# Output projection's last quadrant split over two PSUM banks, with the routing and gather matmuls after it reordered on the tensor engine

A Trainium2 kernel in raw Bass, reviewed for correctness before it was run.

## The reference

~~~python
import jax, jax.numpy as jnp
from jax import lax
import numpy as np
D_MODEL = 1024
BATCH = 1
SEQ = 256
DEPTH = 1
D_MIX = D_MODEL
HEAD_DIM = 64
MLSTM_HEADS = (D_MIX // 2) // HEAD_DIM
MOBA_HEADS = (D_MIX // 2) // HEAD_DIM
MLSTM_WIDTH = MLSTM_HEADS * HEAD_DIM
MOBA_WIDTH = MOBA_HEADS * HEAD_DIM
MLSTM_CHUNK = 128
CONV_WIDTH = 4
MOBA_BLOCK = 256
MOBA_TOPK = 3
MOBA_Q_CHUNK = 64
N_EXPERTS = 32
TOP_K = 4
D_FF = D_MODEL
SWIGLU_LIMIT = 7.0
SWIGLU_ALPHA = 1.702
PLE_DIM = 256
RMS_EPS = 1e-6
PROJ_COLS = 4 * MLSTM_WIDTH + 2 * MLSTM_HEADS + 3 * MOBA_WIDTH
kernel_name = "hymba_mlstm_moba_moe_block"
def rmsnorm(x, g):
    xf = x.astype(jnp.float32)
    y = xf * lax.rsqrt(jnp.mean(xf * xf, axis=-1, keepdims=True) + RMS_EPS)
    return (y * g.astype(jnp.float32)).astype(x.dtype)
def alibi_slopes(n_heads):
    return jnp.exp2(-8.0 * jnp.arange(1, n_heads + 1, dtype=jnp.float32) / n_heads)
def causal_conv_silu(u, w, b):
    K = w.shape[0]
    S = u.shape[1]
    up = jnp.pad(u, ((0, 0), (K - 1, 0), (0, 0)))
    y = b + up[:, 0:S] * w[0]
    for j in range(1, K):
        y = y + up[:, j:j + S] * w[j]
    return jax.nn.silu(y)
def mlstm_chunkwise(q, k, v, i_pre, f_pre):
    B, H, S, Dh = q.shape
    L = MLSTM_CHUNK
    NC = S // L
    lf = jax.nn.log_sigmoid(f_pre.astype(jnp.float32))
    def to_chunks(a):
        a = a.astype(jnp.float32)
        return jnp.moveaxis(a.reshape(a.shape[:2] + (NC, L) + a.shape[3:]), 2, 0)
    xs = (to_chunks(q), to_chunks(k), to_chunks(v), to_chunks(i_pre), to_chunks(lf))
    causal = jnp.tril(jnp.ones((L, L), dtype=bool))
    def step(carry, inp):
        C, n, m = carry
        q_, k_, v_, i_, f_ = inp
        b = jnp.cumsum(f_, axis=-1)
        logD = b[..., :, None] - b[..., None, :] + i_[..., None, :]
        logD = jnp.where(causal, logD, -jnp.inf)
        inter = b + m[..., None]
        m_t = jnp.maximum(inter, jnp.max(logD, axis=-1))
        Dm = jnp.exp(logD - m_t[..., None])
        sc_inter = jnp.exp(inter - m_t)
        s = jnp.einsum('bhtd,bhsd->bhts', q_, k_) * Dm
        num = jnp.einsum('bhts,bhsd->bhtd', s, v_) + sc_inter[..., None] * jnp.einsum('bhvk,bhtk->bhtv', C, q_)
        den = jnp.sum(s, axis=-1) + sc_inter * jnp.einsum('bhk,bhtk->bht', n, q_)
        h = num / jnp.maximum(jnp.abs(den), jnp.exp(-m_t))[..., None]
        bL = b[..., -1]
        logw = bL[..., None] - b + i_
        m_new = jnp.maximum(bL + m, jnp.max(logw, axis=-1))
        w = jnp.exp(logw - m_new[..., None])
        decay = jnp.exp(bL + m - m_new)
        C_new = decay[..., None, None] * C + jnp.einsum('bhs,bhsv,bhsk->bhvk', w, v_, k_)
        n_new = decay[..., None] * n + jnp.einsum('bhs,bhsk->bhk', w, k_)
        return (C_new, n_new, m_new), h
    init = (jnp.zeros((B, H, Dh, Dh), jnp.float32), jnp.zeros((B, H, Dh), jnp.float32),
            jnp.zeros((B, H), jnp.float32))
    _, hs = lax.scan(step, init, xs)
    return jnp.moveaxis(hs, 0, 2).reshape(B, H, S, Dh)
def moba_attention(q, k, v):
    B, H, S, Dh = q.shape
    BS = MOBA_BLOCK
    Qc = MOBA_Q_CHUNK
    S_pad = -(-S // BS) * BS
    q = q.astype(jnp.float32)
    pad = ((0, 0), (0, 0), (0, S_pad - S), (0, 0))
    k = jnp.pad(k.astype(jnp.float32), pad)
    v = jnp.pad(v.astype(jnp.float32), pad)
    NB = S_pad // BS
    n_sel = min(MOBA_TOPK, NB)
    kb = k.reshape(B, H, NB, BS, Dh)
    vb = v.reshape(B, H, NB, BS, Dh)
    kmean = jnp.mean(kb, axis=3)
    slopes = alibi_slopes(H)
    blk_ids = jnp.arange(NB)
    in_blk = jnp.arange(BS)
    gather = jax.vmap(jax.vmap(lambda blocks, idx: blocks[idx]))
    def one_chunk(c):
        t0 = c * Qc
        qc = lax.dynamic_slice_in_dim(q, t0, Qc, axis=2)
        pos_q = t0 + jnp.arange(Qc)
        own = t0 // BS
        gate = jnp.einsum('bhqd,bhnd->bhqn', qc, kmean)
        gate = jnp.where(blk_ids < own, gate, -jnp.inf)
        _, sel = lax.top_k(gate, n_sel)
        sel_valid = sel < own
        ks = gather(kb, sel)
        vs = gather(vb, sel)
        s_sel = jnp.einsum('bhqd,bhqjkd->bhqjk', qc, ks)
        pos_sel = sel[..., None] * BS + in_blk
        dist_sel = (pos_q[:, None, None] - pos_sel).astype(jnp.float32)
        s_sel = s_sel - slopes[:, None, None, None] * dist_sel
        s_sel = jnp.where(sel_valid[..., None], s_sel, -jnp.inf)
        k_own = lax.dynamic_index_in_dim(kb, own, axis=2, keepdims=False)
        v_own = lax.dynamic_index_in_dim(vb, own, axis=2, keepdims=False)
        s_own = jnp.einsum('bhqd,bhkd->bhqk', qc, k_own)
        dist_own = pos_q[:, None] - (own * BS + in_blk)[None, :]
        s_own = s_own - slopes[:, None, None] * dist_own.astype(jnp.float32)
        s_own = jnp.where(dist_own >= 0, s_own, -jnp.inf)
        scores = jnp.concatenate([s_sel.reshape(B, H, Qc, n_sel * BS), s_own], axis=-1)
        probs = jax.nn.softmax(scores, axis=-1)
        p_sel = probs[..., :n_sel * BS].reshape(B, H, Qc, n_sel, BS)
        p_own = probs[..., n_sel * BS:]
        return (jnp.einsum('bhqjk,bhqjkd->bhqd', p_sel, vs)
                + jnp.einsum('bhqk,bhkd->bhqd', p_own, v_own))
    outs = lax.map(one_chunk, jnp.arange(S // Qc))
    return jnp.moveaxis(outs, 0, 2).reshape(B, H, S, Dh)
def moe_ffn(h, w_router, b_router, w_gu, b_gu, w_dn, b_dn):
    B, S, D = h.shape
    t = h.reshape(B * S, D)
    logits = (t @ w_router + b_router).astype(jnp.float32)
    top_vals, top_idx = lax.top_k(logits, TOP_K)
    wts = jax.nn.softmax(top_vals, axis=-1)
    gates = jnp.sum(jax.nn.one_hot(top_idx, N_EXPERTS, dtype=jnp.float32) * wts[..., None], axis=1)
    y = jnp.zeros((B * S, D), jnp.float32)
    for e in range(N_EXPERTS):
        hu = t @ w_gu[e] + b_gu[e]
        glu = jnp.minimum(hu[:, :D_FF], SWIGLU_LIMIT)
        lin = jnp.clip(hu[:, D_FF:], -SWIGLU_LIMIT, SWIGLU_LIMIT)
        act = glu * jax.nn.sigmoid(SWIGLU_ALPHA * glu) * (lin + 1.0)
        y = y + gates[:, e:e + 1] * (act @ w_dn[e] + b_dn[e])
    return y.reshape(B, S, D)
def setup_inputs(seed: int = 0) -> dict:
    key = jax.random.key(seed)
    ks = jax.random.split(key, 24)
    L = DEPTH
    def nrm(k, shape, scale):
        return jax.random.normal(k, shape, jnp.float32) * scale
    return {
        "x": nrm(ks[0], (BATCH, SEQ, D_MODEL), 1.0),
        "p": nrm(ks[1], (DEPTH, BATCH, SEQ, PLE_DIM), 1.0),
        "mix_norm_g": 1.0 + nrm(ks[2], (L, D_MODEL), 0.02),
        "w_in": nrm(ks[3], (L, D_MODEL, PROJ_COLS), D_MODEL ** -0.5),
        "conv_w": nrm(ks[4], (L, CONV_WIDTH, 2 * MLSTM_WIDTH), CONV_WIDTH ** -0.5),
        "conv_b": nrm(ks[5], (L, 2 * MLSTM_WIDTH), 0.02),
        "igate_b": nrm(ks[6], (L, MLSTM_HEADS), 0.1),
        "fgate_b": jnp.linspace(3.0, 6.0, MLSTM_HEADS, dtype=jnp.float32) + nrm(ks[7], (L, MLSTM_HEADS), 0.1),
        "mlstm_head_g": 1.0 + nrm(ks[8], (L, MLSTM_HEADS, HEAD_DIM), 0.02),
        "q_norm_g": 1.0 + nrm(ks[9], (L, HEAD_DIM), 0.02),
        "k_norm_g": 1.0 + nrm(ks[10], (L, HEAD_DIM), 0.02),
        "w_out": nrm(ks[11], (L, D_MIX, D_MODEL), D_MIX ** -0.5),
        "ffn_norm_g": 1.0 + nrm(ks[12], (L, D_MODEL), 0.02),
        "w_router": nrm(ks[13], (L, D_MODEL, N_EXPERTS), D_MODEL ** -0.5),
        "b_router": nrm(ks[14], (L, N_EXPERTS), 0.01),
        "w_gate_up": nrm(ks[15], (L, N_EXPERTS, D_MODEL, 2 * D_FF), D_MODEL ** -0.5),
        "b_gate_up": nrm(ks[16], (L, N_EXPERTS, 2 * D_FF), 0.02),
        "w_down": nrm(ks[17], (L, N_EXPERTS, D_FF, D_MODEL), D_FF ** -0.5),
        "b_down": nrm(ks[18], (L, N_EXPERTS, D_MODEL), 0.02),
        "ple_norm_g": 1.0 + nrm(ks[19], (L, D_MODEL), 0.02),
        "w_ple_gate": nrm(ks[20], (L, D_MODEL, D_MODEL), D_MODEL ** -0.5),
        "w_ple_proj": nrm(ks[21], (L, PLE_DIM, D_MODEL), PLE_DIM ** -0.5),
    }
def reference(x, p, mix_norm_g, w_in, conv_w, conv_b, igate_b, fgate_b, mlstm_head_g,
              q_norm_g, k_norm_g, w_out, ffn_norm_g, w_router, b_router, w_gate_up,
              b_gate_up, w_down, b_down, ple_norm_g, w_ple_gate, w_ple_proj):
    B, S, _ = x.shape
    Wm, Hm, Wb, Hb = MLSTM_WIDTH, MLSTM_HEADS, MOBA_WIDTH, MOBA_HEADS
    splits = [2 * Wm, 3 * Wm, 4 * Wm, 4 * Wm + Hm, 4 * Wm + 2 * Hm,
              4 * Wm + 2 * Hm + Wb, 4 * Wm + 2 * Hm + 2 * Wb]
    def heads(a, n):
        return a.reshape(B, S, n, HEAD_DIM).transpose(0, 2, 1, 3)
    scale = HEAD_DIM ** -0.5
    for l in range(DEPTH):
        h = rmsnorm(x, mix_norm_g[l])
        u = h @ w_in[l]
        ml_qk, ml_v, ml_o, ml_i, ml_f, mb_q, mb_k, mb_v = jnp.split(u, splits, axis=-1)
        ml_qk = causal_conv_silu(ml_qk, conv_w[l], conv_b[l])
        q_m = heads(ml_qk[..., :Wm], Hm) * scale
        k_m = heads(ml_qk[..., Wm:], Hm)
        v_m = heads(ml_v, Hm)
        i_pre = (ml_i + igate_b[l]).transpose(0, 2, 1)
        f_pre = (ml_f + fgate_b[l]).transpose(0, 2, 1)
        h_m = mlstm_chunkwise(q_m, k_m, v_m, i_pre, f_pre)
        h_m = rmsnorm(h_m, mlstm_head_g[l][:, None, :])
        h_m = h_m.transpose(0, 2, 1, 3).reshape(B, S, Wm) * jax.nn.sigmoid(ml_o.astype(jnp.float32))
        q_b = rmsnorm(heads(mb_q, Hb), q_norm_g[l]) * scale
        k_b = rmsnorm(heads(mb_k, Hb), k_norm_g[l])
        v_b = heads(mb_v, Hb)
        h_b = moba_attention(q_b, k_b, v_b).transpose(0, 2, 1, 3).reshape(B, S, Wb)
        mix = jnp.concatenate([h_m, h_b], axis=-1).astype(x.dtype) @ w_out[l]
        x = x + mix.astype(x.dtype)
        y = moe_ffn(rmsnorm(x, ffn_norm_g[l]), w_router[l], b_router[l], w_gate_up[l],
                    b_gate_up[l], w_down[l], b_down[l])
        x = x + y.astype(x.dtype)
        g = jax.nn.sigmoid((rmsnorm(x, ple_norm_g[l]) @ w_ple_gate[l]).astype(jnp.float32))
        x = x + (g * (p[l] @ w_ple_proj[l]).astype(jnp.float32)).astype(x.dtype)
    return x
_drawn_inputs = setup_inputs
def setup_inputs(seed=0):
    import zlib
    import numpy as np
    out = dict(_drawn_inputs(seed))
    spreads = {}
    factors = {'igate_b': 64.0,
     'q_norm_g': 4.822,
     'b_gate_up': 5.928,
     'b_down': 6.833,
     'ple_norm_g': 46.166}
    for name, (base, spread) in spreads.items():
        noise = np.random.default_rng([zlib.crc32(name.encode()), seed]).standard_normal(out[name].shape)
        drawn = base * np.exp(spread * noise) if base else spread * noise
        out[name] = __import__('jax').numpy.asarray(drawn.astype(out[name].dtype))
    for name, factor in factors.items():
        out[name] = (out[name] * factor).astype(out[name].dtype)
    return out
~~~

## The kernel before

This version failed with a data race:

~~~text
PsumBankConflict: PSUM bank conflict (core 0): DVE READ(hu) and the earlier PE WRITE(hu) both use PSUM bank 3, partitions 0-31, and nothing orders them: the earlier instruction is PE instruction #385 and engine DVE is only synchronized with PE instructions through #377. Two engines may not access one 2048-byte PSUM bank within the same 32-partition quadrant at the same time, reads included and whether or not their bytes overlap (here partitions 0-127 on PE and 0-127 on DVE): the bank is one single-ported RAM per partition and the hardware does not arbitrate. On trn2 the NEFF runs to completion and NRT reports TRAINIUM_NC_ERROR_TYPE_PSUM_COLLISION (NRT_EXEC_COMPLETED_WITH_ERR, code 1004), a colliding read can return corrupted data and a colliding Activation or DVE write is mostly dropped; measured for every pairing of a PE write, an Activation read or write and a DVE read or write in one block, clean across quadrants and across banks. Order the two with a semaphore wait, or put them on different banks. (neuron-cc's scheduler fences such pairs, in a pass concourse does not run; Tile serializes the accesses to each PSUM bank.)
Prior Instruction I-1872 :  PE Matmult out=[dt.float32@hu_set+1792:[[2048, 128], [1, 256]]] in=[dt.float32@ring_set+12032:[[40960, 128], [1, 256]], dt.float32@ring_set+33664:[[40960, 128], [1, 128]]] start_tensor_calc=False stop_tensor_calc=True tile_size=(128, 128) tile_position=(0, 0)  update:S[chunk_done]++1
[cut]
~~~

Parts that the change does not touch are left out, as marked.

~~~python
from contextlib import ExitStack
import concourse.bass as bass
from concourse import mybir
F32 = mybir.dt.float32
I32 = mybir.dt.int32
U32 = mybir.dt.uint32
ALU = mybir.AluOpType
ACT = mybir.ActivationFunctionType
AX = mybir.AxisListType
P = 128
EPS = 1e-6
LIMIT = 7.0
ALPHA = 1.702
TOP_K = 4
MASKED = -1.0e30
RING = 10
SLOTS = 64
def hybrid_layer(nc, x, p, mix_norm_g, w_in, conv_w, conv_b, igate_b, fgate_b, mlstm_head_g, q_norm_g,
                 k_norm_g, w_out, ffn_norm_g, w_router, b_router, w_gate_up, b_gate_up, w_down, b_down,
                 ple_norm_g, w_ple_gate, w_ple_proj, out):
    S, D = x.shape[1:]
    H, DH = mlstm_head_g.shape[1:]
    E = w_router.shape[2]
    PLE = p.shape[3]
    K = D // P
    TT = S // P
    W = H * DH
    CONV = conv_w.shape[1]
    PAIRS = E // 2
    NB = 512
    HALVES = D // NB
    IG = 4 * W
    MB = IG + 2 * H
    SECTIONS = [MB, MB + W, MB + 2 * W, 0, W, 2 * W, 3 * W]
    CHUNK_QK, CHUNK_WO_B, CHUNK_WO_A = 3, 7, 8
    J_NORM, J_VB, J_QK, J_V, J_O = 0, 4, 6, 14, 16
    JOB_CHUNK = [0, 0, 1, 1, 2, 2, 3, 3, 3, 3, 4, 4, 4, 4, 5, 5, 6, 6]
    JOBS = len(JOB_CHUNK)
    MOE0 = 9
    PRE_SLOT = [0, 1, 2, 3, 4, 5, 0, 1, 2]
    MOE_SLOT = [3, 4, 5, 6, 0, 1, 7, 9, 2, 8]
    LATE = 16 * 7
    GATE_STEPS = 10
    POST = 7
    CONSTS = 13
    PER_PAIR = 12
    PER_PASS = PER_PAIR * PAIRS
    PLE_PAIR = 12
    NEXT_PAIR = 13
    PLE_AT = PER_PAIR * PLE_PAIR + 5
    POSITIONS = PER_PASS + 1
    FINALS = 2
    TRI = P + S
    ROWS = 10
    QUADS = TT * HALVES
    ROUNDS = PAIRS + 1
# ... lines 57 to 59 left out
    STREAM = UP0 + UP1[0:1] + DOWN0 + UP1[1:4] + DOWN1
    LAST_STREAM = UP0 + UP1 + DOWN0 + DOWN1
    CHUNKS = [(pair,) + part for pair in range(PAIRS) for part in (LAST_STREAM if pair == PAIRS - 1 else STREAM)]
    assert len(CHUNKS) == PER_PASS
    AT = CHUNKS[:PLE_AT] + [None] + CHUNKS[PLE_AT:]
    HALVED = [RING, POSITIONS - 1]
    SLOT_OF = []
# ... lines 67 to 75 left out
    with ctx:
        def sb(name, shape, dt=F32):
            return ctx.enter_context(nc.sbuf_tensor(name, shape, dt))
        def sem(name):
            return ctx.enter_context(nc.semaphore(name))
        hu = ctx.enter_context(nc.psum_tensor("hu", [P, 4, NB], F32))
        po = ctx.enter_context(nc.psum_tensor("po", [P, 2, NB], F32))
        aux = ctx.enter_context(nc.psum_tensor("aux", [P, 2, NB], F32))
# ... lines 84 to 114 left out
        CONST_SLOT = 9
# ... lines 116 to 123 left out
        VX = TT * H * (DH + 1)
# ... lines 125 to 293 left out
        out_dst = out[0].rearrange("(t p) d -> p t d", p=P)
        def slot(n, width, parts):
            return ring[:, PRE_SLOT[n], 0:parts * width].rearrange("p (k n) -> p k n", n=width)
        def wait_chunk(eng, n):
# ... lines 298 to 307 left out
        def wait_part(eng, ps, pair, kind, e, part):
            eng.wait_ge(chunk_done, ps * PER_PASS + (MOE0 + CHUNKS.index((pair, kind, e, part)) + 1))
        def wait_released(eng, ps, m):
            if AT[m] is None:
                eng.wait_ge(ple_ready, ps * QUADS + QUADS)
            else:
                eng.wait_ge(chunk_done, ps * PER_PASS + (MOE0 + CHUNKS.index(AT[m]) + 1))
        def occupant(m):
            return max(i for i in range(min(m, POSITIONS)) if SLOT_OF[i] == SLOT_OF[m])
        def wait_final_chunk(eng, npass, c):
            slot_c = SLOT_OF[POSITIONS + c]
            in_pass = SLOT_OF[:POSITIONS].count(slot_c)
            eng.wait_ge(ring_full[slot_c], npass * (16 * in_pass) + 16 * (PRE_SLOT.count(slot_c) + 1))
        def final_slot(c, width, parts):
            return ring[:, SLOT_OF[POSITIONS + c], 0:parts * width].rearrange("p (k n) -> p k n", n=width)
        def last_of_chunk(j):
            return j + 1 == JOBS or JOB_CHUNK[j + 1] != JOB_CHUNK[j]
        def done_job(j, ins):
            ins.then_inc(chunk_done if last_of_chunk(j) else job_ps, 1)
        def wait_job(eng, j):
            if last_of_chunk(j):
                eng.wait_ge(chunk_done, JOB_CHUNK[j] + 1)
            else:
                eng.wait_ge(job_ps, sum(not last_of_chunk(i) for i in range(j + 1)))
        def selections(pair):
            return pair + 1 + (pair >= NEXT_PAIR)
        def gathers(pair):
            return 2 + 2 * selections(pair - 1) if pair else 2
        QUAD_BANKS = [hu[:, 2, :], hu[:, 3, :], po[:, 0, :], po[:, 1, :]]
        X3_BANKS = [po[:, 1, :], hu[:, 0, :], hu[:, 2, :], hu[:, 3, :]]
        LAST_BANKS = [aux[:, 0, :], aux[:, 1, :], hu[:, 1, :], po[:, 0, :]]
        FIN = [(0, 0, NB), (1, 0, NB), (2, 0, NB), (3, 0, NB // 2), (3, NB // 2, NB)]
        def fin_bank(q, lo, hi):
            return (po[:, 1, :] if lo else LAST_BANKS[q])[:, lo:hi]
        def quad(buf, q):
            return buf[:, q // HALVES, (q % HALVES) * NB:(q % HALVES + 1) * NB]
        negm_d = nc.dram_tensor("negm_scratch", (H, S), F32).ap()
        block = ctx.enter_context(nc.Block())
        @block.sync
        def _(sp):
            for tt in range(TT):
                sp.dma_start(xt[:, tt, :], x_src[:, tt, :]).then_inc(x_loaded[tt], 16)
            def load(n, dst, src):
                if n >= 6:
                    sp.wait_ge(chunk_done, n - 6 + 1)
                sp.dma_start(dst, src).then_inc(ring_full[PRE_SLOT[n]], 16)
            sp.dma_start(slot(0, NB, K)[:, 0:4, :], w_in_k[:, 0:4, SECTIONS[0]:SECTIONS[0] + NB]).then_inc(first_loaded, 16)
            load(0, slot(0, NB, K)[:, 4:K, :], w_in_k[:, 4:K, SECTIONS[0]:SECTIONS[0] + NB])
            sp.wait_ge(zero_ready, 2)
            sp.dma_start(w_if[:, :, 0:2 * H], w_in_k[:, :, IG:IG + 2 * H]).then_inc(small_loaded, 16)
            for n in range(1, len(SECTIONS)):
                load(n, slot(n, NB, K), w_in_k[:, :, SECTIONS[n]:SECTIONS[n] + NB])
                if n == 5:
                    sp.dma_start(pt_in[:], p_src).then_inc(late_loaded, 16)
                    sp.dma_start(g_head[:], mlstm_head_g[0].rearrange("h d -> (h d)")
                                 .rearrange("(o n) -> o n", o=1).to_broadcast([P, W])).then_inc(late_loaded, 16)
                    sp.dma_start(g_perm[:], ffn_norm_g[0].rearrange("(q k) -> q k", k=K)).then_inc(late_loaded, 16)
                    sp.dma_start(brb[:], b_router.to_broadcast([P, E])).then_inc(late_loaded, 16)
            load(CHUNK_WO_B, slot(CHUNK_WO_B, D, 4), w_out_k[:, 4:8, :])
# ... lines 367 to 407 left out
            FREED = [4, 5, 6, 7, 7, 8]
            for m in range(RING):
                if m < len(FREED):
                    sp.wait_ge(chunk_done, FREED[m])
                elif MOE_SLOT[m] in (7, CONST_SLOT):
                    sp.wait_ge(hm_ready, 2)
                elif MOE_SLOT[m] == 2:
                    sp.wait_ge(chunk_done, MOE0)
                else:
                    sp.wait_ge(lpart_ps, TT)
# ... lines 418 to 432 left out
            for i, (q, lo, hi) in enumerate(FIN):
                sp.wait_ge(fin_step, 2 * i + 2)
                sp.dma_start(quad(out_dst, q)[:, lo:hi], quad(xs, q)[:, lo:hi]).then_inc(stored, 16)
            sp.wait_ge(stored, 16 * len(FIN))
        @block.gpsimd
# ... lines 438 to 503 left out
        def _(pe):
# ... lines 505 to 513 left out
                elif j < J_O:
                    pe.wait_ge(v_ready, j - J_V + 1)
                else:
                    pe.wait_ge(og_ready, j - J_O + 1)
            def job(j):
                n = JOB_CHUNK[j]
                bank = hu[:, j % 2, :]
                if j >= 2:
                    evacuated(j - 2)
                if JOB_CHUNK[j - 1] != n:
                    wait_chunk(pe, n)
                if j < J_QK or j >= J_V:
                    tt = j % 2
                    for k in range(K):
                        last = mm(bank, hT[:, k, tt * P:(tt + 1) * P], slot(n, NB, K)[:, k, :],
                                  start=(k == 0), stop=(k == K - 1))
                else:
                    ct = (j - J_QK) % 4
                    for k in range(K):
                        last = mm(bank[:, 0:S], slot(n, NB, K)[:, k, ct * P:(ct + 1) * P], hT[:, k, :],
                                  start=(k == 0), stop=(k == K - 1))
                done_job(j, last)
            def w_out_part(q, ks, lo=0, hi=NB):
                tt, b = divmod(q, HALVES)
                for k in ks:
                    n = CHUNK_WO_B if k >= 4 else CHUNK_WO_A
                    last = mm(hu[:, q, lo:hi], mixT[:, k, tt * P:(tt + 1) * P],
                              slot(n, D, 4)[:, k % 4, b * NB + lo:b * NB + hi],
                              start=(k == 4), stop=(k == 3), skip_group_check=(q == QUADS - 1))
                return last
            def keep_warm(bank, count):
                for j in range(count):
                    tr(bank[:, j % 4 * P:(j % 4 + 1) * P], ident[:], ident[:])
            pe.wait_ge(const_ready, 2)
            keep_warm(hu[:, 1, :], 14)
            pe.wait_ge(mix_loaded, 16)
            for k in range(K):
                last = tr(aux[:, 0, k:k + 1], mix_row[:, k * P:(k + 1) * P], ident[32:33, 32:33])
            last.then_inc(mix_ps, 1)
            for tt in range(TT):
                pe.wait_ge(xs_ready, tt + 1)
                for k in range(K):
                    last = tr(QUAD_BANKS[2 * tt + k // 4][:, (k % 4) * P:(k % 4 + 1) * P], xs[:, tt, k * P:(k + 1) * P], ident[:])
                    if k % 4 == 3:
                        last.then_inc(xT_ps, 1)
            pe.wait_ge(first_loaded, 16)
            pe.wait_ge(hT_act, 4)
            for k in range(4):
                mm(hu[:, 0, :], hT[:, k, 0:P], slot(0, NB, K)[:, k, :], start=(k == 0), stop=False, skip_group_check=True)
            pe.wait_ge(small_loaded, 16 * 3)
            pe.wait_ge(hT_act, 8)
            pe.wait_ge(hT_dve, 2)
            for k in range(K):
# ... lines 567 to 663 left out
            def mlstm_num(h):
# ... lines 665 to 674 left out
                mm(bank[:, n:2 * n], s[:, P:S], vx[:, 0, h, :], start=True, stop=False)
                mm(bank[:, n:2 * n], s[:, S:TRI], vx[:, 1, h, :], start=False, stop=True).then_inc(num_ps, 1)
            def output_transposes(grp, bank):
                pe.wait_ge(hm_ready, grp + 1)
# ... lines 679 to 683 left out
            job(J_V)
            moba_values(H // 2 - 1)
            job(J_V + 1)
            mlstm_scores(0)
            job(J_O)
            mlstm_num(0)
            mlstm_num(1)
            mlstm_scores(1)
            job(J_O + 1)
            mlstm_num(2)
            mlstm_num(3)
            mlstm_scores(2)
            wait_chunk(pe, CHUNK_WO_B)
            for q in range(2):
                pe.wait_ge(og_ready, q + 1)
                w_out_part(q, range(4, 8))
            mlstm_num(4)
            mlstm_num(5)
            mlstm_scores(3)
            output_transposes(0, hu[:, 3, :])
            w_out_part(2, range(4, 8))
            mlstm_num(6)
            mlstm_num(7)
            pe.wait_ge(hmT_ready, 1)
            w_out_part(3, range(4, 8)).then_inc(chunk_done, 1)
            wait_chunk(pe, CHUNK_WO_A)
            for q in range(3):
                w_out_part(q, range(0, 2))
            pe.wait_ge(smat_ready, H)
            output_transposes(1, po[:, 1, :])
            pe.wait_ge(num_ready, H)
            for k in range(PLE // P):
                for tt in range(TT):
                    last = tr(aux[:, 1, k * S + tt * P:k * S + tt * P + P], pt_in[:, tt, k * P:(k + 1) * P], ident[:])
            last.then_inc(pT_ps, 1)
            pe.wait_ge(late_loaded, LATE)
            pe.wait_ge(hmT_ready, 2)
            for q in range(2):
                w_out_part(q, range(2, 4)).then_inc(wo_ps, 1)
            def quad_transposes(q, bank, js=range(4)):
                for j in js:
                    last = tr(bank[:, j * P:(j + 1) * P], quad(xt, q)[:, j * P:(j + 1) * P], ident[:])
                last.then_inc(xq_ps, 1)
            def logit_parts(tt):
                pe.wait_ge(xq_ready, HALVES * (tt + 1) + tt)
                for k in range(K):
                    c = 32 * (k % 4)
                    last = mm(aux[c:c + E, tt, 0:P], w_r[:, k, :], x2T[:, k, tt * P:(tt + 1) * P], start=(k < 4),
                              stop=(k >= 4), skip_group_check=True)
                last.then_inc(lpart_ps, 1)
            def logits(tt):
                pe.wait_ge(lpart_ready, tt + 1)
                mm(aux[:, tt, P:P + E], lpart[:, tt * P:(tt + 1) * P], sel_part[:], start=True, stop=True).then_inc(logit_ps, 1)
            def gather_part(tt, ks):
                for k in ks:
                    last = mm(hu[:, 2 + k // 4, (k % 4) * P:(k % 4 + 1) * P], h2[:, tt, k * P:(k + 1) * P],
                              onehot[:, tt, :, :].rearrange("p e s -> p (e s)"), start=(tt == 0 and k % 4 == 0), stop=(tt == 1),
                              skip_group_check=True)
                return last
            def counts_here():
                pe.wait_ge(mask_ready, 1)
                pe.wait_ge(count_consts, 3)
                pe.wait_ge(hmT_ready, 2)
                mm(po[:, 0, 0:E], before[:], mask[:, 0, :], start=True, stop=True).then_inc(pos_ps, 1)
            def counts_below(tt):
                for b in range(2):
                    last = mm(po[:, 1, b * E:(b + 1) * E], (ones if b or tt == 0 else before)[:], mask[:, tt, :],
                              start=(tt == 0 and b == 0), stop=(tt == 1), skip_group_check=True)
                return last
            pe.wait_ge(y_done, 1)
            quad_transposes(0, hu[:, 0, :])
            w_out_part(2, range(2, 3))
            pe.wait_ge(y_done, 2)
            quad_transposes(1, hu[:, 1, :])
            w_out_part(2, range(3, 4)).then_inc(wo_ps, 1)
            pe.wait_ge(wr_ready, 1)
            logit_parts(0)
            w_out_part(3, range(0, 2), 0, NB // 2)
            logits(0)
            w_out_part(3, range(2, 4), 0, NB // 2).then_inc(wo_ps, 1)
            pe.wait_ge(y_done, 3)
            quad_transposes(2, hu[:, 2, :])
            w_out_part(3, range(0, 4), NB // 2, NB).then_inc(chunk_done, 1)
            pe.wait_ge(half_added, 1)
            quad_transposes(3, hu[:, 1, :], range(0, 2))
            counts_here()
            pe.wait_ge(y_done, 4)
            pe.wait_ge(xq_ready, 3)
            quad_transposes(3, hu[:, 2, :], range(2, 4))
            counts_below(0)
            pe.wait_ge(pT_ready, 1)
            logit_parts(1)
            pe.wait_ge(onehot_ready, 1)
            pe.wait_ge(xs_ready, TT + 1)
            gather_part(0, range(0, 4))
            logits(1)
            gather_part(0, range(4, K))
            keep_warm(hu[:, 0, :], 2)
            pe.wait_ge(mask_ready, 2)
            counts_below(1).then_inc(pos_ps, 1)
            keep_warm(hu[:, 0, :], 3)
            pe.wait_ge(onehot_ready, 2)
            pe.wait_ge(xs_ready, 2 * TT)
            for c in range(2):
                gather_part(1, range(4 * c, 4 * c + 4)).then_inc(xg_ps, 1)
            def gather_half(c, bank):
                for k in range(4 * c, 4 * c + 4):
                    for tt in range(TT):
                        last = mm(bank[:, (k % 4) * P:(k % 4 + 1) * P], h2[:, tt, k * P:(k + 1) * P],
                                  onehot[:, tt, :, :].rearrange("p e s -> p (e s)"), start=(tt == 0), stop=(tt == TT - 1))
                last.then_inc(xg_ps, 1)
            def scatter_expert(q, e, bank):
                tt, n = divmod(q, HALVES)
                r = slice(n * SLOTS, (n + 1) * SLOTS)
                return mm(bank, ghotT[r, e, tt * P:(tt + 1) * P], out_s[r, e, :], start=(e == 0), stop=(e == 1))
            def scatter(tt):
                for e in range(2):
                    for n in range(HALVES):
                        last = scatter_expert(HALVES * tt + n, e, aux[:, n, :])
                last.then_inc(scatter_ps, 1)
            def ple(q):
                tt, n = divmod(q, HALVES)
                for k in range(PLE // P):
                    last = mm(aux[:, n, :], pT[:, k, tt * P:(tt + 1) * P], w_pp[:, k, n * NB:(n + 1) * NB],
                              start=(k == 0), stop=(k == PLE // P - 1))
# ... lines 809 to 845 left out
            with pe.Fori(0, npass) as ps:
                for pair in range(PAIRS):
                    pairs = ps * PAIRS
                    experts = ps * (2 * PAIRS)
                    def up_chunk(e, c):
# ... lines 851 to 857 left out
                        if m == 0:
                            last.then_inc(half_done, 1)
                        up_block(e, rows_of, w, 2 * c + 1).then_inc(chunk_done, 1)
                        if c == 2:
                            up_bias(e, 2 * pair + e)
                    def down_chunk(e, h, bank):
# ... lines 864 to 875 left out
                        else:
                            wait_position(pe, ps, m)
                            last = down_rows(h, w, bank, range(4))
                        last.then_inc(chunk_done, 1)
                    def ple_quad(q):
                        if q >= HALVES:
                            pe.wait_ge(ple_ready, ps * QUADS + (q - HALVES + 1))
                        ple(q)
                    pe.wait_ge(xg_ready, ps * (2 * PAIRS) + (gathers(pair) - 1))
                    if pair == 0:
                        pe.wait_ge(y_done, ps * (QUADS * ROUNDS) + QUADS)
                    up_chunk(0, 0)
                    pe.wait_ge(xg_ready, ps * (2 * PAIRS) + gathers(pair))
# ... lines 889 to 893 left out
                    if pair:
                        pe.wait_ge(y_done, ps * (QUADS * ROUNDS) + (pair * QUADS + QUADS + 2))
                        scatter(1)
                    up_chunk(0, 2)
# ... lines 898 to 911 left out
                    if pair < PAIRS - 1:
                        if pair == PLE_PAIR:
                            wait_position(pe, ps, PLE_AT)
                            pe.wait_ge(y_done, ps * (QUADS * ROUNDS) + (pair * QUADS + 2 * QUADS))
                            ple_quad(0)
                        pe.wait_ge(actT_ready, experts + (2 * pair + 1))
# ... lines 918 to 921 left out
                        if pair == NEXT_PAIR:
                            pe.wait_ge(onehot_ready, pairs + (selections(pair) + 1))
                            pe.wait_ge(y_done, ps * (QUADS * ROUNDS) + (pair * QUADS + 2 * QUADS))
                            for c in range(2):
                                gather_half(c, aux[:, c, :])
# ... lines 927 to 933 left out
                        if pair == 0:
                            pe.wait_ge(y_done, ps * (QUADS * ROUNDS) + (pair * QUADS + QUADS + 2))
                            bias_y(1)
                        elif pair == PLE_PAIR:
# ... lines 938 to 940 left out
                        if pair == PLE_PAIR:
                            pe.wait_ge(ple_ready, ps * QUADS + QUADS)
                        elif pair == NEXT_PAIR:
                            pe.wait_ge(xg_ready, ps * (2 * PAIRS) + (gathers(pair) + 2))
                        pe.wait_ge(y_done, ps * (QUADS * ROUNDS) + (pair * QUADS + 2 * QUADS))
                        for c in range(2):
                            gather_half(c, aux[:, c, :])
# ... lines 948 to 953 left out
                    else:
# ... lines 955 to 963 left out
                        pe.wait_ge(out_s_ready, experts + (2 * pair + 1))
                        pe.wait_ge(y_done, ps * (QUADS * ROUNDS) + (pair * QUADS + 2 * QUADS))
                        for q in range(QUADS):
                            scatter_expert(q, 0, LAST_BANKS[q])
# ... lines 968 to 973 left out
            for q in range(QUADS):
                pe.wait_ge(y_done, npass * (ROUNDS * QUADS) + (q + 1))
                quad_transposes(q, X3_BANKS[q])
            for q, lo, hi in FIN:
# ... lines 978 to 990 left out
        def _(dve):
# ... lines 992 to 997 left out
            for tt in range(TT):
                r = rstd(tt)
                v.tensor_scalar(xs[:, tt, :], xt[:, tt, :], r, None, ALU.mult).then_inc(xs_ready, 1)
                if tt == 0:
                    dve.wait_ge(mix_ps, 1)
# ... lines 1003 to 1014 left out
            def normed_half(i):
                ss = small[:, 0:H]
                dve.wait_ge(sq_ready, i + 1)
                v.tensor_reduce(ss, xs[:, i % 2, 0:W].rearrange("p (h d) -> p h d", h=H), AX.X, ALU.add).then_inc(nstat, 1)
                dve.wait_ge(nroot, i + 1)
                v.reciprocal(small[:, 3 * H:4 * H], small[:, 2 * H:3 * H]).then_inc(nstat, 1)
# ... lines 1021 to 1063 left out
            def moba_max(h):
# ... lines 1065 to 1067 left out
                v.scalar_tensor_tensor(out=b, in0=dist[:], scalar=slope, in1=po[:, h % 2, 0:TRI],
                                       op0=ALU.mult, op1=ALU.add).then_inc(bias_ready, 1)
                dve.wait_ge(bias_ready, h + 1)
                v.tensor_reduce(negmax[:, h % 2, 0:1], b[:, 0:P], AX.X, ALU.max, negate=True).then_inc(bmax_ready, 1)
# ... lines 1072 to 1081 left out
            def convolved(h):
# ... lines 1083 to 1085 left out
                 .then_inc(conv_step, 1)
                for back in range(1, CONV):
                    dve.wait_ge(conv_step, CONV * h + back)
                    v.scalar_tensor_tensor(out=qkT[:, h, back:S], in0=src[:, 0:S - back],
                                           scalar=cols[:, h, 5 - back:6 - back], in1=qkT[:, h, back:S],
                                           op0=ALU.mult, op1=ALU.add).then_inc(conv_step, 1)
            moba_max(0)
            moba_max(1)
            for i in range(H // 2):
                normalised(2 * i)
                normalised(2 * i + 1)
                convolved(2 * i)
                convolved(2 * i + 1)
                if i + 1 < H // 2:
                    moba_max(2 * i + 2)
                    moba_max(2 * i + 3)
            def residual(q):
                dve.wait_ge(wo_ps, q + 1)
                if q < QUADS - 1:
                    v.tensor_tensor(quad(xt, q), quad(xt, q), hu[:, q, :], ALU.add).then_inc(y_done, 1)
                    return
                for lo, hi, added in ((0, NB // 2, half_added), (NB // 2, NB, y_done)):
                    if lo:
                        dve.wait_ge(chunk_done, CHUNK_WO_A + 1)
                    v.tensor_tensor(quad(xt, q)[:, lo:hi], quad(xt, q)[:, lo:hi], hu[:, q, lo:hi], ALU.add).then_inc(added, 1)
            post = [0]
            def step(ins):
                post[0] += 1
                ins.then_inc(post_step, 1)
                dve.wait_ge(post_step, post[0])
            def mlstm_output(grp):
                heads = slice(4 * grp, 4 * grp + 4)
                def st(c):
                    return small[:, 64 + 8 * c:72 + 8 * c].rearrange("p (t h) -> p t h", t=TT)
                def wide(c):
                    return st(c).rearrange("p t (h o) -> p t h o", o=1).to_broadcast([P, TT, 4, DH])
                dve.wait_ge(num_ready, 4 * grp + 4)
                dve.wait_ge(emc_ready, 1)
                den = num[:, :, heads, DH]
                h4 = hm[:, :, grp * S:(grp + 1) * S]
                h4 = h4.rearrange("p t (h d) -> p t h d", h=4)
                sq4 = hm[:, :, W + grp * S:W + (grp + 1) * S].rearrange("p t (h d) -> p t h d", h=4)
                step(v.scalar_tensor_tensor(out=st(0), in0=den, scalar=-1.0, in1=den, op0=ALU.mult, op1=ALU.max))
                step(v.tensor_tensor(st(0), st(0), emc[:, :, heads], ALU.max))
                step(v.reciprocal(st(1), st(0)))
                step(v.tensor_tensor(h4, num[:, :, heads, 0:DH], wide(1), ALU.mult))
                dve.wait_ge(post_sq, grp + 1)
                step(v.tensor_reduce(st(2), sq4, AX.X, ALU.add))
                dve.wait_ge(post_act, grp + 1)
# ... lines 1135 to 1145 left out
            def tile_rstd(tt):
                dve.wait_ge(ss_ready, TT + HALVES * (tt + 1) + tt)
                c = 24 + 2 * tt
                if tt:
                    v.tensor_tensor(stat[:, 38:39], stat[:, c:c + 1], stat[:, 39:40], ALU.add).then_inc(part_summed, 1)
                    dve.wait_ge(part_summed, 1)
                first = 38 if tt else c
                v.tensor_tensor(stat[:, 2 + tt:3 + tt], stat[:, first:first + 1], stat[:, c + 1:c + 2], ALU.add).then_inc(sum_ready, 1)
                rstd(TT + tt)
            def route_tile(tt):
# ... lines 1156 to 1161 left out
                routed(v.tensor_tensor(eq[:, tt, :, :],
                                       iota_e[:].rearrange("p (e o) -> p e o", o=1).to_broadcast([P, E, TOP_K]),
                                       topi[:, tt, 0:TOP_K].rearrange("p (o k) -> p o k", o=1).to_broadcast([P, E, TOP_K]),
                                       ALU.is_equal))
                v.tensor_reduce(mask[:, tt, :], eq[:, tt, :, :], AX.X, ALU.add).then_inc(mask_ready, 1)
                v.tensor_scalar(stat[:, 32 + tt:33 + tt], top[:, tt, 0:1], -1.0, None, ALU.mult).then_inc(negtop_ready, 1)
            def positions(tt):
# ... lines 1169 to 1175 left out
            def exponents(h):
# ... lines 1177 to 1179 left out
                elif h == 2:
                    dve.wait_ge(bo_ps, H // 2)
                v.tensor_scalar(d[:, 0:S], negbc[:, h, :], acol[:, 0, h:h + 1], 0.0, ALU.add, ALU.min).then_inc(expo_ready, 1)
                v.tensor_scalar(d[:, S:TRI], negbc[:, h, P:S], acol[:, 1, h:h + 1], 0.0, ALU.add, ALU.min)\
                 .then_inc(expo_ready, 1)
# ... lines 1185 to 1223 left out
            routed(v.tensor_reduce(cnt[:, 4:5], cnt[:, 1:4], AX.X, ALU.add))
            v.tensor_scalar(npass_i[:], cnt[0:1, 4:5], 1.0, None, ALU.add).then_inc(npass_ready, 1)
            def gathered(count, banks, rows_of):
                for c in range(2):
# ... lines 1228 to 1240 left out
            def add_y(tt, banks):
                for n in range(HALVES):
                    q = tt * HALVES + n
                    v.tensor_tensor(quad(xt, q), quad(xt, q), banks[q], ALU.add).then_inc(y_done, 1)
            dve.wait_ge(npass_ready, 1)
            npass = dve.value_load(npass_i[0:1, 0:1], min_val=1, max_val=S // SLOTS)
            with dve.Fori(0, npass) as ps:
                for pair in range(PAIRS):
                    pairs = ps * PAIRS
                    experts = ps * (2 * PAIRS)
                    def activation(e):
# ... lines 1252 to 1262 left out
                        v.scalar_tensor_tensor(out=glu, in0=lin, scalar=1.0, in1=glu,
                                               op0=ALU.add, op1=ALU.mult).then_inc(act_ready, 1)
                    if pair:
                        wait_part(dve, ps, pair - 1, 1, 1, 1)
                    else:
                        dve.wait_ge(chunk_done, ps * PER_PASS + MOE0)
                    for tt in range(TT):
                        for e in range(2):
# ... lines 1271 to 1281 left out
                    for tt in range(TT):
                        dve.wait_ge(scatter_ps, ps * (TT * ROUNDS) + (pair * TT + tt + 1))
                        add_y(tt, [aux[:, 0, :], aux[:, 1, :]] * TT)
                    dve.wait_ge(y_done, ps * (QUADS * ROUNDS) + (pair * QUADS + 2 * QUADS))
                    if pair == 0:
                        v.memset(bias[64:64 + E, :], 0.0).then_inc(bdn_cleared, 1)
# ... lines 1288 to 1297 left out
                dve.wait_ge(onehot_ready, pairs + (PAIRS + 2))
                v.tensor_scalar(posm[:], posm[:], -float(SLOTS), None, ALU.add).then_inc(posm_step, 1)
                dve.wait_ge(posm_step, ps + 1)
                for tt in range(TT):
                    dve.wait_ge(scatter_ps, ps * (TT * ROUNDS) + (PAIRS * TT + tt + 1))
                    add_y(tt, LAST_BANKS)
                dve.wait_ge(y_done, ps * (QUADS * ROUNDS) + (QUADS * ROUNDS + QUADS))
            def quad_columns(q):
                dve.wait_ge(xq_ps, QUADS + q + 2)
                for j in range(4):
                    k = 4 * (q % HALVES) + j
# ... lines 1309 to 1312 left out
            for tt in range(TT):
                dve.wait_ge(ss_ready, 3 * TT + HALVES * (tt + 1) + 1)
                c = 28 + 2 * tt
                v.tensor_tensor(stat[:, 4 + tt:5 + tt], stat[:, c:c + 1], stat[:, c + 1:c + 2], ALU.add).then_inc(sum_ready, 1)
                rstd(2 * TT + tt)
            for i, (q, lo, hi) in enumerate(FIN):
                dve.wait_ge(fin_sig, i + 1)
                if i == 0:
                    dve.wait_ge(ple_ready, npass * QUADS)
                v.tensor_tensor(quad(xs, q)[:, lo:hi], quad(lin2, q)[:, lo:hi], quad(ple_s, q)[:, lo:hi], ALU.mult)\
                 .then_inc(fin_step, 1)
                dve.wait_ge(fin_step, 2 * i + 1)
                v.tensor_tensor(quad(xs, q)[:, lo:hi], quad(xs, q)[:, lo:hi], quad(xt, q)[:, lo:hi], ALU.add).then_inc(fin_step, 1)
        @block.scalar
        def _(act):
# ... lines 1328 to 1345 left out
            for tt in range(TT):
                act.wait_ge(x_loaded[tt], 16)
                a.activation(xs[:, tt, :], xt[:, tt, :], ACT.Square, accum_out=stat[:, tt:tt + 1]).then_inc(ss_ready, 1)
                act.wait_ge(ss_ready, tt + 1)
                root(tt, stat[:, tt:tt + 1], False)
# ... lines 1351 to 1382 left out
            def moba_pair(i):
                act.wait_ge(bo_ps, i + 1)
                a.copy(mixT[:, 4 + i, :], (aux[:, 1, :] if i % 2 else hu[:, 3, :])[:, 0:S]).then_inc(bo_ready, 1)
            def probabilities_transposed(h):
                act.wait_ge(pnT_ps, h + 1)
# ... lines 1388 to 1418 left out
            def output_tile(grp, bank):
                act.wait_ge(hmT_ps, grp + 1)
                a.copy(mixT[:, 2 * grp:2 * grp + 2, :].rearrange("p k s -> p (k s)"), bank).then_inc(hmT_ready, 1)
            v_tile(0)
            moba_pair(3)
# ... lines 1424 to 1446 left out
            def quad_squares(q, col, buf):
                act.wait_ge(ss_ready, TT + col - 24 + (col >= 28))
                a.activation(buf, quad(xt, q), ACT.Square, accum_out=stat[:, col:col + 1]).then_inc(ss_ready, 1)
            def quad_columns_x2(q):
                act.wait_ge(xq_ps, q + 1)
# ... lines 1452 to 1461 left out
            def x2_squares(q):
                act.wait_ge(y_done, q + 1)
                quad_squares(q, 24 + q, junk)
            def last_squares(col, lo, hi, count):
                act.wait_ge(ss_ready, count)
                a.activation(junk[:, 0:hi - lo], quad(xt, QUADS - 1)[:, lo:hi], ACT.Square, accum_out=stat[:, col:col + 1])\
# ... lines 1468 to 1496 left out
            with act.Fori(0, npass) as ps:
                for pair in range(PAIRS):
# ... lines 1499 to 1503 left out
                    def transposed_act(e):
                        act.wait_ge(actT_ps, experts + (2 * pair + e + 1))
                        a.copy(actT.rearrange("p f s -> p (f s)"), po[:, 1, :]).then_inc(actT_ready, 1)
                    def expert_out(e, bank):
                        wait_part(act, ps, pair, 1, e, 1)
                        a.copy(out_s[:, e, :], bank).then_inc(out_s_ready, 1)
                    def ple_quad(q):
                        act.wait_ge(ple_ps, ps * QUADS + (q + 1))
                        a.copy(quad(ple_s, q), aux[:, q % HALVES, :]).then_inc(ple_ready, 1)
                    act.wait_ge(ghotT_ps, pairs + (pair + 1))
                    a.copy(ghotT.rearrange("p e t -> p (e t)"), po[:, 1, :]).then_inc(ghotT_ready, 1)
                    sigmoid(0)
                    transposed_act(0)
# ... lines 1517 to 1535 left out
            def quad_columns_x3(tt):
                q = 2 * tt
                act.wait_ge(xq_ps, QUADS + q + 2)
                for j in range(4):
                    a.activation(x3T[:, j, tt * P:(tt + 1) * P], X3_BANKS[q][:, j * P:(j + 1) * P], ACT.Copy,
                                 scale=cols[:, j, 1:2]).then_inc(hT_act, 1)
            def x3_squares(q):
                act.wait_ge(y_done, npass * (ROUNDS * QUADS) + (q + 1))
                quad_squares(q, 28 + q, y_junk)
            x3_squares(0)
# ... lines 1546 to 1558 left out
_INS = ['x', 'p', 'mix_norm_g', 'w_in', 'conv_w', 'conv_b', 'igate_b', 'fgate_b', 'mlstm_head_g', 'q_norm_g',
        'k_norm_g', 'w_out', 'ffn_norm_g', 'w_router', 'b_router', 'w_gate_up', 'b_gate_up', 'w_down', 'b_down',
        'ple_norm_g', 'w_ple_gate', 'w_ple_proj']
def kernel(**inputs):
# ... lines 1563 to 1567 left out
    for name in _INS:
        a = np.ascontiguousarray(inputs[name])
        arrays[f"in_{name}"] = a
        args.append(nc.dram_tensor(f"in_{name}", a.shape, mybir.dt.from_np(a.dtype), kind="ExternalInput").ap())
    args.append(nc.dram_tensor("out_x", inputs["x"].shape, F32, kind="ExternalOutput").ap())
# ... lines 1573 to 1576 left out
~~~

## The change

The last quadrant of the output projection is evacuated in two halves, so that the residual add of the first half starts while the tensor engine still accumulates the second. Each half now has its own PSUM bank: the first stays in `hu[:, 3, :]` and the second moves to `po[:, 0, :]`, chosen by a helper `out_bank` that the matmuls and the residual add share. The expert-count matmuls, which also use `po[:, 0, :]`, move behind the residual add. The second tile's logits and part of the gather are reordered so that useful matmuls fill the time the warm-up transposes used to fill.

~~~diff
--- before.py
+++ after.py
@@ -338,8 +338,10 @@
         LAST_BANKS = [aux[:, 0, :], aux[:, 1, :], hu[:, 1, :], po[:, 0, :]]
         FIN = [(0, 0, NB), (1, 0, NB), (2, 0, NB), (3, 0, NB // 2), (3, NB // 2, NB)]
         def fin_bank(q, lo, hi):
             return (po[:, 1, :] if lo else LAST_BANKS[q])[:, lo:hi]
+        def out_bank(q, lo):
+            return po[:, 0, :] if lo else hu[:, q, :]
         def quad(buf, q):
             return buf[:, q // HALVES, (q % HALVES) * NB:(q % HALVES + 1) * NB]
         negm_d = nc.dram_tensor("negm_scratch", (H, S), F32).ap()
         block = ctx.enter_context(nc.Block())
@@ -534,13 +536,13 @@
                                   start=(k == 0), stop=(k == K - 1))
                 done_job(j, last)
             def w_out_part(q, ks, lo=0, hi=NB):
                 tt, b = divmod(q, HALVES)
+                bank = out_bank(q, lo)
                 for k in ks:
                     n = CHUNK_WO_B if k >= 4 else CHUNK_WO_A
-                    last = mm(hu[:, q, lo:hi], mixT[:, k, tt * P:(tt + 1) * P],
-                              slot(n, D, 4)[:, k % 4, b * NB + lo:b * NB + hi],
-                              start=(k == 4), stop=(k == 3), skip_group_check=(q == QUADS - 1))
+                    last = mm(bank[:, lo:hi], mixT[:, k, tt * P:(tt + 1) * P],
+                              slot(n, D, 4)[:, k % 4, b * NB + lo:b * NB + hi], start=(k == 4), stop=(k == 3))
                 return last
             def keep_warm(bank, count):
                 for j in range(count):
                     tr(bank[:, j % 4 * P:(j % 4 + 1) * P], ident[:], ident[:])
@@ -704,9 +706,10 @@
             w_out_part(2, range(4, 8))
             mlstm_num(6)
             mlstm_num(7)
             pe.wait_ge(hmT_ready, 1)
-            w_out_part(3, range(4, 8)).then_inc(chunk_done, 1)
+            w_out_part(3, range(4, 8), 0, NB // 2)
+            w_out_part(3, range(4, 8), NB // 2, NB).then_inc(chunk_done, 1)
             wait_chunk(pe, CHUNK_WO_A)
             for q in range(3):
                 w_out_part(q, range(0, 2))
             pe.wait_ge(smat_ready, H)
@@ -765,24 +768,22 @@
             quad_transposes(2, hu[:, 2, :])
             w_out_part(3, range(0, 4), NB // 2, NB).then_inc(chunk_done, 1)
             pe.wait_ge(half_added, 1)
             quad_transposes(3, hu[:, 1, :], range(0, 2))
-            counts_here()
             pe.wait_ge(y_done, 4)
             pe.wait_ge(xq_ready, 3)
             quad_transposes(3, hu[:, 2, :], range(2, 4))
-            counts_below(0)
+            counts_here()
             pe.wait_ge(pT_ready, 1)
             logit_parts(1)
+            counts_below(0)
+            logits(1)
             pe.wait_ge(onehot_ready, 1)
             pe.wait_ge(xs_ready, TT + 1)
-            gather_part(0, range(0, 4))
-            logits(1)
-            gather_part(0, range(4, K))
-            keep_warm(hu[:, 0, :], 2)
+            gather_part(0, range(0, 6))
             pe.wait_ge(mask_ready, 2)
             counts_below(1).then_inc(pos_ps, 1)
-            keep_warm(hu[:, 0, :], 3)
+            gather_part(0, range(6, K))
             pe.wait_ge(onehot_ready, 2)
             pe.wait_ge(xs_ready, 2 * TT)
             for c in range(2):
                 gather_part(1, range(4 * c, 4 * c + 4)).then_inc(xg_ps, 1)
@@ -1106,9 +1107,9 @@
                     return
                 for lo, hi, added in ((0, NB // 2, half_added), (NB // 2, NB, y_done)):
                     if lo:
                         dve.wait_ge(chunk_done, CHUNK_WO_A + 1)
-                    v.tensor_tensor(quad(xt, q)[:, lo:hi], quad(xt, q)[:, lo:hi], hu[:, q, lo:hi], ALU.add).then_inc(added, 1)
+                    v.tensor_tensor(quad(xt, q)[:, lo:hi], quad(xt, q)[:, lo:hi], out_bank(q, lo)[:, lo:hi], ALU.add).then_inc(added, 1)
             post = [0]
             def step(ins):
                 post[0] += 1
                 ins.then_inc(post_step, 1)
~~~

## The check

The check is the build for the chip, then a run in the instruction-level simulator with its race detector on. The run must end, and the outputs must be finite and agree with the reference within bounds. The ways it can end:

A. it passes
B. a data race: two accesses to the same memory (SBUF, PSUM or DRAM) that nothing orders, a PSUM bank conflict among them
C. a semaphore race: a wait that different increments can meet, or an increment or clear that is not ordered with a wait and can change what the wait sees
D. deadlock or hang: instructions wait on each other for ever, whether the build finds the cycle, the simulator stops, or the run times out
E. NaN or inf turns up in an output or on the way
F. wrong values: finite, but they differ from the reference by more than the check allows
G. a read of memory that was never written or still holds another tile's data, or an access out of bounds
H. the build refuses the kernel: no space, an operand or instruction that the hardware rules do not allow, or a check of the builder such as low-precision accumulation
I. the chip stops the program with an error

## The review, before the run

**The old conflict.** DVE read `hu[:, 3, 0:256]` after `wo_ps` reached 4, while PE wrote `hu[:, 3, 256:512]`. Now `out_bank(3, 256)` is `po[:, 0, :]`, so the second-half matmuls and the first-half add touch different banks. The Trainium skill (PSUM — Partial Sum Buffer) makes bank and quadrant the unit of conflict, so this pair is clean.

**`po[:, 0]`, first write.** `w_out_part(3, range(4, 8), NB // 2, NB)` now opens a group there right after `mlstm_num(7)`. The previous tenant appears to be the mLSTM scores of the last head pair, which DVE reads into the matrix `s`.
- The explicit `pe.wait_ge(smat_ready, H)` comes later, before `output_transposes(1, po[:, 1, :])`, so it does not cover this write.
- `mlstm_num(6)` and `mlstm_num(7)` use `s` as an operand, so they must already have waited for it. That wait is in lines left out.
- The numerators themselves cannot be in `po` beside the scores: 384 + 130 columns exceed 512. The `num_ready` wait before the `aux[:, 1]` transposes points to `aux`.

This is the place that deserves the least trust, but the data dependence closes it.

**`po[:, 0]`, while the group is open.** PE code from there to the stop is visible. It writes `po[:, 1]`, `aux` and `hu`, never `po[:, 0]`. `counts_here`, which starts a group in `po[:, 0, 0:E]`, was moved behind `pe.wait_ge(y_done, 4)`. The fourth `y_done` is the add that reads `po[:, 0, 256:512]`, because the first half increments `half_added` instead. Write after read is ordered.

**Accumulation flags.** Each half sees k = 4..7 and then 0..3, with one `start` at k = 4 and one `stop` at k = 3, over the same columns in its own bank. No other start falls in either zero region, so dropping `skip_group_check` is sound. The sums are in the same order as before.

**Semaphores.**
- `chunk_done` still gets one increment for chunk 7, on the later half, and one for chunk 8. DVE's wait for 9 and the ring's waits hold; both halves have read the weights by then.
- `wo_ps` reaches 4 on the first half.
- `xq_ps` reaches 5, which matches `QUADS + q + 2` later.
- `ss_ready` reaches 7 after the split squares, and the later waits for 9 and 11 agree.
- `pos_ps` still gets one increment from `counts_here` and one from `counts_below(1)`, both from PE.

**Deadlock.** `counts_here` now also follows `y_done` 4 and `xq_ready` 3.
- The second half of `residual(3)` needs only `chunk_done` 9, which PE signals first. The old order already put `half_added` ahead of the counts, and both halves are in one function.
- `xq_ready` 3 comes from the Activation column copies of quadrant 2, which have no visible dependence on positions. Part of that engine's order is not shown.
- `logits(1)` moved ahead of the one-hot wait needs `lpart_ready` 2, which follows `logit_parts(1)`. No partial gather signals anyone before `xg_ps`.

**Other banks.**
- `counts_below(0)` follows `counts_here`, which waits for `hmT_ready` 2 and `mask_ready` 1, so `po[:, 1]` is free and the mask exists. DVE reads `po[:, 0]` for tile 0 while PE writes `po[:, 1]`: different banks.
- `gather_part(0, range(0, 6))` writes `hu[:, 2]` after `xq_ready` 5 and `hu[:, 3]` after `y_done` 4. k = 4 clears bank 3's bits; k = 6 and 7, issued after `counts_below(1)`, find them clear and overwrite. All precede tile 1's accumulation.
- `logits(1)` in `aux[:, 1, P:P + E]` follows the read of `logit_parts(1)`.
- The removed `keep_warm` calls carried no semaphore, and nothing reads their output.

**Shapes.** `bank[:, lo:hi]` gives 256 columns for matmul and add alike, and for q < 3 `out_bank` returns the full `hu[:, q, :]`. Nothing reads the unused halves.

What remains is code not shown, and later phases that the earlier failure may have hidden.

A 75, B 10, C 2, D 5, E 1, F 4, G 1, H 1, I 1.

Forecast: A

## The result

The version passed the check. It also gave the right result on a Trainium2 chip.

## Why

**What failed before.** The tool message places the PE write at `hu_set+1792`. With `[P, 4, NB]` and `NB = 512`, 1792 is 3·512 + 256, the second half of `hu[:, 3, :]`. It carries `stop_tensor_calc=True` and increments `chunk_done`, so it is the k = 3 matmul of `w_out_part(3, range(0, 4), NB // 2, NB)`.

DVE was synchronized only through PE instruction #377. Counting back from #385, four matmuls and the four transposes of `quad_transposes(2, hu[:, 2, :])` leave #377 for the matmul that increments `wo_ps`, if waits are not counted. So the reader is the first-half add. The halves had disjoint columns but one bank.

**Why that pair is clean now.** `return po[:, 0, :] if lo else hu[:, q, :]` gives the second half another bank. Matmul and add both call `out_bank`. Had the add kept `hu[:, q, lo:hi]`, it would have read columns the output projection no longer writes (not run).

**Accumulation.** The early call was split in two, so each bank gets its own `start` at k = 4 and its own `stop` at k = 3. Had the early call stayed whole, k = 4 to 7 of columns 256 to 511 would have gone to `hu[:, 3, :]`. The later matmuls into `po[:, 0, :]` would then have had no `start`, and those columns of the residual would be wrong (not run). No other group visible in the printed PE code starts in `po[:, 0, :]` while the half is open.

**Release of `po[:, 0, :]`.** `counts_here` writes `po[:, 0, 0:E]`. In the old order it stood after `pe.wait_ge(half_added, 1)` and before `pe.wait_ge(y_done, 4)`. Kept there, the wait for `half_added` would not cover the add that reads columns 256 to 511 of `po[:, 0, :]`. `counts_here` itself also waits for `mask_ready` 1, which DVE raises; whether DVE does so after that add is in omitted lines. If it does not, that would be the same kind of bank conflict in a new place (not run). It now follows `pe.wait_ge(y_done, 4)`. The first half of quadrant 3 increments `half_added`, so the fourth `y_done` can only be the add that reads `po[:, 0, :]`.

**No cycle from the later counts.** In PE order the `chunk_done` increment of the second half comes first, then the wait for `half_added`, then the wait for `y_done` 4, then `counts_here`. DVE's second add waits for `chunk_done` 9, already signalled by that point. `pos_ps` still rises once in `counts_here` and once at `counts_below(1)`.

**Reordered gathers.** `gather_part(0, range(0, 6))` starts both gather banks, at k = 0 and k = 4. The parts k = 6 and 7 come after `counts_below(1)`, without `start`, into columns whose bits k = 4 cleared. Both come before `gather_part(1, ...)` adds to them. `hu[:, 2, :]` is free because `logit_parts(1)` waits for `xq_ready` 5; `hu[:, 3, :]` is free after `half_added`.

**Not settled.** Which wait hands `po[:, 0, :]` from its earlier use to the second half's k = 4 matmul cannot be told from the printed lines. The passing race check shows that an order exists, not which line makes it. The removed `keep_warm` calls carried no increments; their effect on speed was not measured here.

## On a chip

The race detector checks ordering in the simulator, while the PSUM page of the Trainium skill says that a collision on the chip can return wrong data, near the edge of the overlap even without an error; the right result on a Trainium2 chip agrees with the detector. That result does not show how the timing or the speed came out, and nothing shown settles that.

## The review in hindsight

The forecast was right. The deciding step was to treat `po[:, 0, :]` as a new shared bank and check both ends of its use: "The fourth `y_done` is the add that reads `po[:, 0, 256:512]`, because the first half increments `half_added` instead." That shows that `counts_here`, where it now stands, follows the add, so the next use of `po[:, 0, :]` does not bring the conflict back. Counting one `start` and one `stop` per half closed the numerics.

One step was firmer than its support. On the earlier tenant of `po[:, 0, :]` the review says "the data dependence closes it", but the tenant and the wait were both inferred, because the lines that would show them are left out. The pass agrees with the inference and does not identify the wait. The review did name this as the place of least trust and kept 10 for a race.

## What to carry to other kernels

When a PSUM conflict is cured by moving half of an output to another bank, redo the check for the new bank: who used it before, who uses it next, and which wait separates each from the moved data. Disjoint columns of one bank are no protection, as the failed version shows. Where `start` opens the accumulation, as here, each half also needs its own first matmul with `start` in its own bank, so every call that accumulates into the old range has to be split the same way, and the reader has to follow.
